# A change to a kernel

A Trainium2 kernel in raw Bass. Each change is traced through the code before it is run; then its result is given, and at the end why.

## The inputs

From the reference program:

~~~python
D_MODEL = 2048
BATCH = 1
SEQ = 256
DEPTH = 1
D_CONV = D_MODEL // 2
CONV_WIDTH = 3
N_HEADS = 16
N_KV_HEADS = 4
HEAD_DIM = 64
D_ATTN = N_HEADS * HEAD_DIM
D_KV = N_KV_HEADS * HEAD_DIM
WINDOW = 128
BLOCK = 128
ROPE_THETA = 10000.0
N_BRANCH = 2
D_FF = 5632
EPS = 1e-6
SPLIT_SIZES = (D_CONV, D_CONV, D_CONV, D_ATTN, D_KV, D_KV, D_MODEL, D_MODEL)
SPLIT_POINTS = tuple(int(p) for p in np.cumsum(SPLIT_SIZES)[:-1])
D_IN_PROJ = int(sum(SPLIT_SIZES))
D_MIX = D_MODEL
CONV_CH = D_MIX // 2
N_Q_HEADS = (D_MIX - CONV_CH) // HEAD_DIM
N_KV_HEADS_2 = 2
GQA_GROUP = N_Q_HEADS // N_KV_HEADS_2
ATTN_CH = N_Q_HEADS * HEAD_DIM
KV_CH = N_KV_HEADS_2 * HEAD_DIM
IN_COLS = 2 * CONV_CH + ATTN_CH + 2 * KV_CH
CONV_K = 31
ROT_DIM = HEAD_DIM // 4
ROPE_THETA_2 = 500000.0
N_KEYS = 128
N_EXPERTS = N_KEYS * N_KEYS
PEER_HEADS = 8
PEER_KEY_DIM = 256
PEER_HALF = PEER_KEY_DIM // 2
PEER_TOPK = 16
PEER_CHUNK = 128
_drawn_inputs = setup_inputs
def setup_inputs(seed=0):
    out = dict(first_inputs(seed))
    for name, value in second_inputs(seed + 1).items():
        if name != "x":
            out[name + "_2"] = value
    return out
def setup_inputs(seed=0):
    import zlib
    import numpy as np
    out = dict(_drawn_inputs(seed))
    spreads = {}
    factors = {'b_gate': 4.656,
     'sink_logits': 8.0,
     'norm1_g_2': 2.89,
     'conv_ln_g_2': 13.504,
     'conv_ln_b_2': 13.058,
     'q_norm_g_2': 7.602,
     'k_norm_g_2': 8.0,
     'attn_sinks_2': 164.902,
     'conv_dw_b_2': 6.001,
     'norm2_g_2': 5.788}
    for name, (base, spread) in spreads.items():
        noise = np.random.default_rng([zlib.crc32(name.encode()), seed]).standard_normal(out[name].shape)
        drawn = base * np.exp(spread * noise) if base else spread * noise
        out[name] = __import__('jax').numpy.asarray(drawn.astype(out[name].dtype))
    for name, factor in factors.items():
        out[name] = (out[name] * factor).astype(out[name].dtype)
    return out
~~~

## The kernel

This version passes the check below. Parts that the changes do not touch are left out, as marked.

~~~python
from contextlib import ExitStack
import numpy as np
import concourse.bass as bass
from concourse import mybir
F32 = mybir.dt.float32
F32R = mybir.dt.float32r
BF16 = mybir.dt.bfloat16
I32 = mybir.dt.int32
U32 = mybir.dt.uint32
ALU = mybir.AluOpType
ACT = mybir.ActivationFunctionType
AX = mybir.AxisListType
D = 2048
S = 256
# ... lines 15 to 18 left out
CONSTS = {}
PARAMS = {}
def _columns(table, sizes):
    at = 0
    for name, n in sizes:
# ... lines 24 to 40 stand in the diff
    put("mask1", np.where(np.abs(k - q) <= 128, 0.0, -1e30))
    put("mask2", np.where((k <= q) & (q - k < 128), 0.0, -1e30))
    inv = np.float32(10000.0) ** (-np.arange(32, dtype=np.float32) / np.float32(32))
    ang = (q.astype(np.float32) * inv[None, None, :]).astype(np.float32)
    put("cos", np.concatenate([np.cos(ang), np.cos(ang)], -1))
    put("sin", np.concatenate([-np.sin(ang), np.sin(ang)], -1))
    invf = np.float32(500000.0) ** (-np.arange(0, 16, 2, dtype=np.float32) / np.float32(16))
    put("invf", np.tile(invf, (128, 1)))
    put("iota", np.tile(np.arange(128), (128, 1)))
    return c
def transforms():
    n = 288
    def wave(f, s):
        ang = 2.0 * np.pi * ((np.asarray(f)[:, None] * np.asarray(s)[None, :]) % n) / n
        return np.cos(ang), -np.sin(ang)
    low, high, last = np.arange(128), np.arange(128, 144), np.arange(144, 145)
    def forward(s):
        (lr, li), (hr, hi), (er, _) = wave(low, s), wave(high, s), wave(last, s)
# ... lines 59 to 64 left out
    for t in range(2):
        lr, li, one, other, _, _ = forward(128 * t + np.arange(128))
        part("in")[:, 322 * t:322 * t + 322] = np.concatenate([lr, li, one, other]).T
    lr, li, _, _, same, cross = forward(30 - np.arange(31))
    part("weights")[0:31] = np.concatenate([lr, li, same, cross]).T
    lr, li, one, _, _, _ = forward(np.arange(256))
# ... lines 71 to 73 left out
    back[66, 2] = 1.0
    return d.astype(np.float32)
class Plan:
# ... lines 77 to 86 stand in the diff
    "res1": (0, 2, 2), "ffn_sum": (0, 1, 6), "ffn_spread": (1, 3, 0),
    "f": (0, 1, 2), "taps1": (0, 2, 4), "silu": (0, 1, 0), "glu": (0, 1, 2), "glu_half": (0, 1, 2),
    "d": (0, 0, 2), "dl": (0, 4, 4), "gains": (0, 0, 1), "rot": (0, 0, 3), "rot_sin": (0, 2, 2),
# ... lines 90 to 102 left out
PE_, ACT_, DVE_ = range(3)
TAKEN = {
    "q": ((DVE_, 7),), "kv": ((DVE_, 8), (ACT_, 2)), "ct": ((DVE_, 1),), "pr": ((DVE_, 1),), "cb": ((DVE_, 1),),
    "ga": ((DVE_, 2),), "ya": ((DVE_, 2),), "gt": ((DVE_, 2),), "yb": ((DVE_, 2),), "res1": ((DVE_, 2),),
    "f": ((DVE_, 1),), "d": ((DVE_, 2),), "dl": ((DVE_, 2),), "h2": ((DVE_, 2),), "q2": ((DVE_, 2),),
    "o2": ((DVE_, 2),), "o2_last": ((DVE_, 2),), "wq": ((ACT_, 2),), "wq_both": ((DVE_, 1),), "us": ((DVE_, 1),), "x": ((DVE_, 1),),
    "y": ((DVE_, 2),),
}
THIRDS = (range(0, 4), range(4, 8), range(8, 11))
def third_of(q):
    return next(n for n, th in enumerate(THIRDS) if q in th)
def plan():
    p = Plan()
    p.steps, p.units, p.unit_of = [], [], []
    p.pair, p.last, p.first, p.before, p.prior, p.previous = {}, {}, {}, {}, {}, {}
    p.bank, p.freed = {}, {}
    def emit(*step):
        p.steps.append(step)
# ... lines 121 to 160 left out
    def prepare(n):
        while divided[0] <= min(n, len(p.units) - 1):
            i = divided[0]
            divided[0] += 1
            land(i + NRAW - 1)
            emit("divide", i)
    background, beside, evacuations = [], [], []
# ... lines 168 to 183 left out
        for _ in range(n):
# ... lines 185 to 206 left out
    def product(step_, n, halfway=None):
# ... lines 208 to 214 left out
        both = step_[0] in ("f", "x", "us", "wq_both", "ct", "pr", "cb")
        for u in range(n):
# ... lines 217 to 220 left out
            prepare(len(p.unit_of) + look[0])
            emit("mm", len(p.unit_of))
            p.unit_of.append((step_, u, u == 0, u == n - 1))
# ... lines 224 to 229 left out
    turn = [0]
    holder = [None] * 4
    held = set()
    def spare(step_, r, *by):
        while turn[0] % 4 in held:
            turn[0] += 1
        i = turn[0] % 4
        turn[0] += 1
        p.bank[step_, r], p.freed[step_, r] = i, holder[i] or ()
        holder[i] = tuple((eng, of, k) for eng, of, k in by)
        return i
    def spare_two(step_, *by):
        turn[0] += turn[0] % 2
# ... lines 243 to 248 stand in the diff
        if s == 2:
            yield
        me = ("turn", s, g)
# ... lines 252 to 259 stand in the diff
            for g in range(2):
                me = ("att_q", n, t, g)
                spare(me, 0, (ACT_, me, 1))
                emit(*me)
                yield
            me = ("att_k", n, t)
            spare(me, 0, (DVE_, me, 1))
            emit(*me)
            yield
# ... lines 269 to 275 stand in the diff
            spare(me, 0, (DVE_, me, 1))
            if seen[qt] == 2:
                spare(me, 1, (ACT_, me, 1))
            emit(*me)
        def values(qt, half):
            me = ("att_value", n, qt, half)
            spare(me, 0, (DVE_, me, 1))
# ... lines 283 to 287 left out
        for qt in range(2):
            emit("att_sink", n, qt)
            yield
            emit("att_exp", n, qt, 0)
            yield
            emit("att_exp", n, qt, 1)
# ... lines 294 to 296 left out
            for g in range(4):
                if g < 2:
                    emit("att_exp", n, qt, g + 2)
# ... lines 300 to 313 left out
    def keep_busy(r):
        spare(("busy", r), 0, (PE_, ("busy", r), 1))
        emit("busy", r)
# ... lines 317 to 327 left out
    emit("ident")
# ... lines 329 to 332 left out
    emit("load", 2)
    land(4)
    emit("load", 3)
# ... lines 336 to 350 stand in the diff
        emit("q", g)
    product(("kv",), 8)
    emit("kv")
    background.append(attention(1, (2, 2)))
# ... lines 355 to 360 left out
    emit("gain", 0)
# ... lines 362 to 369 left out
    def mixed(js):
        for j in js:
            me = ("mix", j)
            for t in range(2):
                spare(me, t, (DVE_, me, t + 1))
# ... lines 375 to 524 left out
        me = ("n2_turn", q)
# ... lines 526 to 532 left out
    for _ in turned_scaled(0):
# ... lines 534 to 550 left out
        me = ("keys", g)
# ... lines 552 to 564 left out
        background.extend(choose(t, g) for t in range(2))
# ... lines 566 to 596 left out
        me = ("tables",)
# ... lines 598 to 682 left out
class Waits:
    def __init__(self, e):
        self.e, self.passed = e, {}
    def wait_ge(self, sem, value):
        if self.passed.get(id(sem), 0) < value:
            self.passed[id(sem)] = value
            self.e.wait_ge(sem, value)
# ... lines 690 to 692 left out
def _program(nc, a, out, ctx):
    PLAN = plan()
    UNIT, GROUP_OF, LAST, FIRST = PLAN.units, PLAN.unit_of, PLAN.last, PLAN.first
    def sem(name):
        return ctx.enter_context(nc.semaphore(name))
# ... lines 698 to 706 left out
    CONST = at("CONST", [128, N_CONST])
# ... lines 708 to 713 left out
    RES = at("RES", [128, 2, D])
    UN = at("UN", [128, 2, D])
    gb_at = base[0]
    GB = at("GB", [128, D])
# ... lines 718 to 720 left out
    XX = at("XX", [128, 16, 2, S], F32R)
    XH, XL = XX[:, :, 0, :], XX[:, :, 1, :]
# ... lines 723 to 777 left out
    PS = ctx.enter_context(nc.psum_tensor("PS", [128, 4096], F32))
    def bank(i):
        return PS[:, 512 * i:512 * i + 512]
    def const(name):
        o, n = CONSTS[name]
        return CONST[:, o:o + n]
    def par(name, i, n=1):
        o, _ = PARAMS[name]
        return PAR[:, o + i:o + i + n]
    ident = const("ident")
# ... lines 788 to 812 left out
    ATT = {
        1: (q_tok, k_tok, V1, QT, KT, RES[:].rearrange("p t (h k) -> p (t h) k", k=256),
            UN[:].rearrange("p t (h k) -> p t h k", k=128), const("mask1"), SINK[:, 0, :], 0, 4, (2, 2)),
        2: (Z2[:, :, 0:1024], KD2, V2, QT, KT2, UN[:].rearrange("p t (h k) -> p (t h) k", k=256), PT2,
            const("mask2"), SINK[:, 1, :], 8, 2, (1, 2)),
    }
    STATS = [[SM[:, o + 16 * j:o + 16 * j + 16] for j in range(5)] for o in (32, 112)]
# ... lines 820 to 838 left out
    def spare(step, r=0):
        return bank(4 + PLAN.bank[step, r])
    def dft(name):
        o, n = DFT[name]
        return DF[:, o:o + n]
# ... lines 844 to 850 stand in the diff
    l_aside = {(c, j): sem(f"l_aside{c}_{j}") for c in (3, 4) for j in range(4)}
    l_back = [sem(f"l_back{j}") for j in range(4)]
    l_pass = [sem(f"l_pass{i}") for i in range(2)]
    l_gates = sem("l_gates")
    l_x, l_ident, l_const, l_par, l_small, l_gb, l_gb1, l_bi, l_gb2, l_keys, l_out = [sem("l_" + n) for n in (
        "x", "ident", "const", "par", "small", "gb", "gb1", "bi", "gb2", "keys", "out")]
    def count(engine, step, k=None):
        return PLAN.start[step][engine] + (COUNTS[step[0]][engine] if k is None else k)
    def P(*step, k=None):
        return count(PE_, step, k)
    def A(*step, k=None):
        return count(ACT_, step, k)
    def V(*step, k=None):
        return count(DVE_, step, k)
    def until_free(step, r=0):
        return [((s_pe, s_act, s_dve)[eng], count(eng, of, k)) for eng, of, k in PLAN.freed[step, r]]
# ... lines 867 to 869 left out
    def multiplied(step, u=None):
# ... lines 871 to 876 left out
    s_half = {step: sem("s_half_" + step[0]) for step in HALVES}
    block = ctx.enter_context(nc.Block())
    @block.sync
    def sync(e):
        w = Waits(e)
# ... lines 882 to 891 stand in the diff
                name, g, u, n = UNIT[j]
                if j >= NRAW:
                    w.wait_ge(s_lo, j - NRAW + 1)
                e.dma_start(RAW[:, j % NRAW, 0:n], a[name][g, u]).then_inc(l_raw[j % NRAW], 16)
            elif kind == "gain" and k[0] == 0:
                w.wait_ge(s_dve, V("cb", 1, 1))
                e.dma_start(GB[:], a["norms"][1].partition_broadcast(128)).then_inc(l_gb, 16)
            elif kind == "again":
                w.wait_ge(s_pe, P("att_turn", 1, 1, 3))
                e.dma_start(RES[:], xin).then_inc(l_x, 16)
            elif kind == "gain" and k[0] == 1:
                w.wait_ge(s_dve, V("turn_mul", 1, 3))
                e.dma_start(GB[:], a["norms"][2].partition_broadcast(128)).then_inc(l_gb, 16)
            elif kind == "gain":
                w.wait_ge(s_dve, V("mix", 3))
                e.dma_start(GB1[:], a["norms"][3].partition_broadcast(128)).then_inc(l_gb1, 16)
# ... lines 908 to 928 left out
            elif kind == "store":
                c = slice(512 * k[0], 512 * k[0] + 512)
                for t in range(2):
                    w.wait_ge(s_dve, V("y", 7, k[0], k=t + 1))
                    e.dma_start(out[128 * t:128 * t + 128, c], RES[:, t, c]).then_inc(l_out, 16)
        w.wait_ge(l_out, 128)
    @block.gpsimd
    def gpsimd(e):
        w = Waits(e)
        for step in PLAN.steps:
            kind, *k = step
# ... lines 940 to 946 stand in the diff
                e.dma_start(QKG[:, 0, :], a["qkg"][0].partition_broadcast(128)).then_inc(l_small, 16)
                e.dma_start(QKG[:, 1, :], a["qkg"][1].partition_broadcast(128)).then_inc(l_small, 16)
                e.dma_start(POSI[:], a["pos"]).then_inc(l_small, 16)
            elif kind == "gate_row":
# ... lines 951 to 955 left out
                e.dma_start(BG[j % 2][:], a["b_gate"][512 * j:512 * j + 512].partition_broadcast(128)).then_inc(
                    l_row[j % 2], 16)
            elif kind == "bias":
                w.wait_ge(s_mm, multiplied(LAST_DOWN))
                e.dma_start(BI, a["b_qkv_2"].partition_broadcast(128)).then_inc(l_bi, 16)
# ... lines 961 to 964 left out
            elif kind == "row2":
# ... lines 966 to 968 left out
                e.dma_start(BR, a["b_conv_2"][512 * n:512 * n + 512].partition_broadcast(128)).then_inc(l_row2, 16)
# ... lines 970 to 972 left out
            elif kind == "keys_in":
                w.wait_ge(s_pe, P("ln_turn", 1))
                e.dma_start(GB[:], a["norms"][4].partition_broadcast(128)).then_inc(l_gb2, 16)
# ... lines 976 to 978 left out
    def tensor(e):
        w = Waits(e)
# ... lines 981 to 987 stand in the diff
                w.wait_ge(s_dve, V("att_value", 1, 1, 1))
            elif kind == "res1":
                w.wait_ge(s_dve, V("mix", j))
            elif kind == "f":
                w.wait_ge(s_dve, V("turn", 1, j))
# ... lines 993 to 995 left out
            elif kind in ("h2", "q2"):
                w.wait_ge(s_dve, V("turn", 2, j))
# ... lines 998 to 1064 left out
        for step in PLAN.steps:
# ... lines 1066 to 1068 left out
            elif kind == "busy":
                w.wait_ge(l_ident, 16)
                for s, n in until_free(step):
                    w.wait_ge(s, n)
                for _ in range(12):
                    m = e.matmul(spare(step)[:, 0:128], ident, ident, start=True, stop=True, skip_group_check=True)
                m.then_inc(s_pe, 1)
            elif kind in ("turn", "n2_turn"):
                q = k[-1]
                for t in range(2):
                    w.wait_ge(s_dve, V(*(("turn_mul", *k) if kind == "turn" else ("n2_mul", q)), k=t + 1))
                    for s, n in until_free(step, t):
                        w.wait_ge(s, n)
# ... lines 1082 to 1087 stand in the diff
                w.wait_ge(s_dve, V("yb", j))
                for t in range(2):
                    for s, n in until_free(step, t):
                        w.wait_ge(s, n)
                    for i in range(4):
                        c = 128 * (4 * j + i)
                        m = e.transpose(spare(step, t)[:, 128 * i:128 * i + 128], GAT[:, t, c:c + 128], ident)
                    m.then_inc(s_pe, 1)
            elif kind in ("first_spread", "ffn_spread"):
                w.wait_ge(s_act, A(kind, k=2))
                for s, n in until_free(step):
                    w.wait_ge(s, n)
                for t in range(2):
                    m = e.matmul(spare(step)[:, 128 * t:128 * t + 128], const("mean"), RD[:, t, :], start=True,
                                 stop=True, skip_group_check=True)
                m.then_inc(s_pe, 1)
            elif kind in ("att_q", "att_k"):
                q_in, k_in, nkv = ATT[k[0]][0], ATT[k[0]][1], ATT[k[0]][10]
                w.wait_ge(s_dve, V("kv") if k[0] == 1 else V("hn6", 1))
                for s, n in until_free(step):
                    w.wait_ge(s, n)
                b = spare(step)
                if kind == "att_q":
                    for j in range(4):
                        c = 128 * (4 * k[2] + j)
                        m = e.transpose(b[:, 128 * j:128 * j + 128], q_in[:, k[1], c:c + 128], ident)
# ... lines 1114 to 1117 left out
            elif kind == "att_score":
                a_, qt, g = k
                _, _, _, qc, kc, _, _, _, _, _, nkv, seen = ATT[a_]
                n_k = 128 * seen[qt]
                w.wait_ge(s_act, A("att_q", a_, 1, 1))
                w.wait_ge(s_dve, V("att_k", a_, 1))
# ... lines 1124 to 1133 left out
            elif kind in ("att_turn", "att_turn_one"):
                a_, qt, g = k
                sc, seen = ATT[a_][5], ATT[a_][11]
# ... lines 1137 to 1144 left out
            elif kind == "att_value":
                a_, qt, half = k
                _, _, v_tok, _, _, _, pt, _, _, _, nkv, seen = ATT[a_]
                per = 8 // nkv
                w.wait_ge(s_act, A("kv") if a_ == 1 else A("hn0", 1))
                turned = "att_turn" if seen[qt] == 2 else "att_turn_one"
                w.wait_ge(s_dve, V(turned, a_, qt, 2 * half + 1))
                if seen[qt] == 2:
                    w.wait_ge(s_act, A(turned, a_, qt, 2 * half + 1))
# ... lines 1154 to 1267 left out
    def scalar(e):
        w = Waits(e)
        def copy(dst, src, scale=None):
            return e.activation(dst, src, ACT.Copy) if scale is None else e.activation(dst, src, ACT.Copy, scale=scale)
        for step in PLAN.steps:
            kind, *k = step
            if kind == "divide":
# ... lines 1275 to 1279 left out
                copy(HI[:, i % NHI, 0:n], RAW[:, i % NRAW, 0:n]).then_inc(s_hi, 1)
# ... lines 1281 to 1285 left out
            elif kind in ("turn", "n2_turn"):
                q = k[-1]
                if kind == "n2_turn":
                    w.wait_ge(s_mm, multiplied(("h2", 3)))
                elif k[0]:
                    w.wait_ge(s_mm, multiplied(("gt", 3) if k[0] == 1 else ("f", 10, 1, 1)))
# ... lines 1292 to 1297 stand in the diff
                w.wait_ge(l_xq[g], 16)
                for t in range(2):
                    e.activation(junk0[:, t, c], RES[:, t, c], ACT.Square, accum_out=SSQ[:, t, g:g + 1]).then_inc(s_act, 1)
# ... lines 1301 to 1309 left out
            elif kind in ("first_spread", "ffn_spread"):
                if kind == "first_spread":
                    w.wait_ge(l_const, 16)
# ... lines 1313 to 1315 left out
                for t in range(2):
                    copy(RD[:, t, :], ident, y1[:, t:t + 1]).then_inc(s_act, 1)
                w.wait_ge(s_pe, P(kind))
                copy(RS[:], spare(step)[:, 0:S], 1024.0).then_inc(s_act, 1)
            elif kind == "kv":
                w.wait_ge(s_dve, V("first_sum"))
                for t in range(2):
                    w.wait_ge(s_mm, multiplied(step))
                    w.wait_ge(s_dve, V("kv", k=3 + 5 * t))
                    copy(V1[:, t, :], banks(step)[t][:, 256:512], SM[:, 12 + t:13 + t]).then_inc(s_act, 1)
            elif kind == "att_q":
                a_, t, g = k
                w.wait_ge(s_pe, P(*step))
                copy(ATT[a_][3][:, 4 * g:4 * g + 4, 128 * t:128 * t + 128], four(spare(step)), 0.125).then_inc(s_act, 1)
# ... lines 1330 to 1333 left out
            elif kind == "att_exp":
                a_, qt, g = k
                sc, n = ATT[a_][5], 128 * ATT[a_][11][qt]
                _, ng, _, rsum, _ = STATS[qt]
                w.wait_ge(s_dve, V("att_sink", a_, qt, k=2))
# ... lines 1339 to 1341 left out
            elif kind == "att_div":
                a_, qt, g = k
                sc, n = ATT[a_][5], 128 * ATT[a_][11][qt]
                rd = STATS[qt][4]
                w.wait_ge(s_dve, V("att_exp", a_, qt, g))
                for h in range(4 * g, 4 * g + 4):
                    copy(sc[:, h, 0:n], sc[:, h, 0:n], rd[:, h:h + 1]).then_inc(s_act, 1)
            elif kind == "att_turn":
# ... lines 1350 to 1352 left out
                w.wait_ge(s_dve, V("att_k", a_, 1))
                w.wait_ge(s_pe, P(*step, k=2))
                copy(ATT[a_][6][:, 1, 4 * g:4 * g + 4, :], four(spare(step, 1))).then_inc(s_act, 1)
# ... lines 1356 to 1363 left out
            elif kind == "cw":
# ... lines 1365 to 1367 left out
                for c in range(4):
                    copy(CT[:, c, :], PR[:, c, :], par("cw1", 3 * (4 * half + c) + 1)).then_inc(s_act, 1)
            elif kind in ("ct", "pr", "cb"):
# ... lines 1371 to 1374 left out
                copy(BF[:], halves(step)[:, :, 1, :]).then_inc(s_act, 1)
                if kind == "cb":
# ... lines 1377 to 1379 left out
                    copy(FH[:, n:n + 2, :], CT[:, 2 * i:2 * i + 2, :]).then_inc(s_act, 1)
# ... lines 1381 to 1386 left out
            elif kind == "mix":
# ... lines 1388 to 1390 left out
                for t in range(2):
                    w.wait_ge(s_pe, P(*step, k=t + 1))
                    copy(FH[:, n:n + 4, 128 * t:128 * t + 128], four(spare(step, t))).then_inc(s_act, 1)
# ... lines 1394 to 1402 left out
            elif kind in ("f", "x", "us", "wq_both"):
# ... lines 1404 to 1413 left out
                copy(BF[:] if kind == "f" else BP[:], halves(step)[:, :, 1, :]).then_inc(s_act, 1)
# ... lines 1415 to 1427 left out
            elif kind == "glu":
# ... lines 1429 to 1431 left out
                copy(blocks(FH, q - THIRDS[n][0]), GV[q % 2][:]).then_inc(s_act, 1)
            elif kind == "glu_half":
# ... lines 1434 to 1436 left out
                copy(blocks(FH, q - THIRDS[2][0])[:, 2 * b:2 * b + 2], GV[q % 2][:, 2 * b:2 * b + 2]).then_inc(s_act, 1)
            elif kind == "dl":
                g = k[1]
                c = slice(512 * g, 512 * g + 512)
                for t in range(2):
# ... lines 1442 to 1444 left out
                    e.activation(JUNK[:, t, :], RES[:, t, c], ACT.Square, accum_out=SSQ[:, t, g:g + 1]).then_inc(s_act, 1)
# ... lines 1446 to 1519 left out
            elif kind == "keys":
                g, = k
                w.wait_ge(s_dve, V("att_value", 2, 1, 1))
                for t in range(2):
                    w.wait_ge(s_pe, P("keys", g, k=t + 1))
                    copy(SUB[:, t, 4 * g:4 * g + 4, :], four(spare(step, t))).then_inc(s_act, 1)
# ... lines 1526 to 1530 left out
            elif kind == "gates_out":
# ... lines 1532 to 1536 left out
                for i in range(2):
                    copy(GM[i][:, :, 8 * blk:8 * blk + 8], src[:, 16 * i:16 * i + 16]).then_inc(s_act, 1)
                if blk >= 2:
                    w.wait_ge(l_pass[blk % 2], 16 * (blk // 2))
                copy(PASS[:, blk % 2].rearrange("p i (k s) -> p (i k) s", s=8), src[:, 32:64]).then_inc(s_act, 1)
# ... lines 1542 to 1546 left out
            elif kind == "first_mul":
# ... lines 1548 to 1550 left out
                copy(blocks(GM[0], j), blocks(UF, j)).then_inc(s_act, 1)
            elif kind == "second_mul":
                j, = k
                w.wait_ge(s_dve, V("second_mul", j, k=1))
                copy(blocks(FH, j), HB[:]).then_inc(s_act, 1)
            elif kind == "split_up":
# ... lines 1557 to 1559 left out
                copy(blocks(FH, j), blocks(GM[2] if c == 0 else GM[0], j)).then_inc(s_act, 1)
            elif kind == "split_aside":
# ... lines 1562 to 1564 left out
                copy(blocks(FH, j), HB[:]).then_inc(s_act, 1)
# ... lines 1566 to 1571 left out
            elif kind == "weigh":
# ... lines 1573 to 1575 left out
                copy(blocks(FH, j), HB[:]).then_inc(s_act, 1)
    @block.vector
    def vector(e):
# ... lines 1579 to 1581 left out
        def rstd(step, n, ss, inv_n, v, y):
            e.tensor_scalar(v, ss, inv_n, EPS, ALU.mult, ALU.add).then_inc(s_dve, 1)
# ... lines 1584 to 1590 left out
            e.scalar_tensor_tensor(out=y, in0=ss, scalar=1.5, in1=y, op0=ALU.add, op1=ALU.mult).then_inc(s_dve, 1)
        def rope(step, n, dst, src, t, nh, before):
# ... lines 1593 to 1603 left out
            e.tensor_tensor(dst, dst, z, ALU.add).then_inc(s_dve, 1)
        def taps(step, n, dst, src, name, c):
            e.scalar_tensor_tensor(out=dst[:, 1:S], in0=src[:, 0:S - 1], scalar=par(name, 3 * c), in1=dst[:, 1:S],
                                   op0=ALU.mult, op1=ALU.add).then_inc(s_dve, 1)
            w.wait_ge(s_dve, V(*step, k=n + 1))
            e.scalar_tensor_tensor(out=dst[:, 0:S - 1], in0=src[:, 1:S], scalar=par(name, 3 * c + 2),
                                   in1=dst[:, 0:S - 1], op0=ALU.mult, op1=ALU.add).then_inc(s_dve, 1)
# ... lines 1611 to 1614 left out
        NEG = -3.0e38
        def best(step, n, v, idx, s):
# ... lines 1617 to 1620 left out
            e.match_replace(s, v[:, 0:8], s, NEG).then_inc(s_dve, 1)
# ... lines 1622 to 1632 left out
        def candidates(step, n, h):
            sh = [128, 16, 16]
            e.tensor_tensor(CAND[:, h], v16[:, 32 * h:32 * h + 16].unsqueeze(2).to_broadcast(sh),
                            v16[:, 32 * h + 16:32 * h + 32].unsqueeze(1).to_broadcast(sh), ALU.add).then_inc(s_dve, 1)
# ... lines 1637 to 1639 left out
        def pick(step, n, t, g, side, op, bits):
# ... lines 1641 to 1646 left out
            e.tensor_tensor(CANE[:], first16.unsqueeze(1).to_broadcast([128, 16, 16, 2]),
                            which.rearrange("p (q j) -> p q j", j=2).unsqueeze(2).to_broadcast([128, 16, 16, 2]),
                            ALU.is_equal).then_inc(s_dve, 1)
            w.wait_ge(s_dve, V(*step, k=n + 3))
            for h in range(2):
                e.tensor_tensor(c5[:, h], c5[:, h], f5[:, h, side].unsqueeze(1).to_broadcast([128, 8, 16, 2]),
                                ALU.mult).then_inc(s_dve, 1)
            w.wait_ge(s_dve, V(*step, k=n + 5))
            e.tensor_reduce(half.rearrange("p (q j) -> p q j", j=2), CANE[:].rearrange("p q m j -> p q j m"), AX.X,
                            ALU.add).then_inc(s_dve, 1)
# ... lines 1657 to 1664 left out
        for step in PLAN.steps:
# ... lines 1666 to 1671 left out
            elif kind == "one":
                e.memset(SM[:, 24:25], 1.0).then_inc(s_dve, 1)
            elif kind == "turn_mul":
# ... lines 1675 to 1684 stand in the diff
                else:
                    w.wait_ge(s_act, A("dl", 2, g))
                    w.wait_ge(s_dve, V("gains"))
                    w.wait_ge(s_dve, V("dl", 2, g))
                for t in range(2):
                    e.tensor_tensor(UN[:, t, c], RES[:, t, c], gb[:, c], ALU.mult).then_inc(s_dve, 1)
            elif kind in ("turn", "n2_turn"):
                q = k[-1]
                for t in range(2):
# ... lines 1694 to 1699 stand in the diff
                w.wait_ge(s_dve, V(kind, k=1))
                rstd(step, 1, ss1, 1.0 / D, v1, y1)
            elif kind == "first_cos":
                w.wait_ge(l_const, 16)
                w.wait_ge(s_dve, V("first_sum"))
                for i, name in enumerate(("cos", "sin")):
                    raw = const(name).rearrange("p (t c) -> p t c", t=2)
                    for t in range(2):
                        e.tensor_scalar(CSY[:, i, t, :], raw[:, t, :], y1[:, t:t + 1], None,
                                        ALU.mult).then_inc(s_dve, 1)
            elif kind == "first_spread":
                w.wait_ge(s_act, A("first_spread"))
# ... lines 1712 to 1718 stand in the diff
                    rope(step, 4 * t, q_tok[:, t, 512 * g:512 * g + 512].rearrange("p (h d) -> p h d", d=64),
                         banks(step)[t].rearrange("p (h d) -> p h d", d=64), t, 8,
                         V("q", g, k=4) if t else V("q", 0) if g else 0)
# ... lines 1722 to 1729 left out
            elif kind == "att_k":
                a_, t = k
                nkv = ATT[a_][10]
                w.wait_ge(s_pe, P(*step))
                e.tensor_copy(ATT[a_][4][:, 0:nkv, 128 * t:128 * t + 128],
                              spare(step)[:, 0:128 * nkv].rearrange("p (k s) -> p k s", k=nkv)).then_inc(s_dve, 1)
# ... lines 1736 to 1742 stand in the diff
                    w.wait_ge(s_pe, P(turned, a_, 0, g))
                elif a_ == 1:
# ... lines 1745 to 1756 stand in the diff
                sink = ATT[a_][8]
                w.wait_ge(l_small, 80)
                w.wait_ge(s_dve, V("att_score", a_, qt, 3))
                e.tensor_tensor(mx, mx, sink, ALU.max).then_inc(s_dve, 1)
                w.wait_ge(s_dve, V(*step, k=1))
                e.tensor_scalar(ng, mx, -1.0, None, ALU.mult).then_inc(s_dve, 1)
                e.tensor_tensor(es, sink, mx, ALU.subtract).then_inc(s_dve, 1)
            elif kind == "att_exp":
                a_, qt, g = k
                _, _, es, rsum, rd = STATS[qt]
                c = slice(4 * g, 4 * g + 4)
                w.wait_ge(s_act, A("att_sink", a_, qt))
                w.wait_ge(s_act, A(*step))
                e.tensor_tensor(rd[:, c], rsum[:, c], es[:, c], ALU.add).then_inc(s_dve, 1)
# ... lines 1771 to 1784 left out
            elif kind in ("ct", "pr", "cb"):
# ... lines 1786 to 1788 left out
                e.tensor_tensor(BF[:], halves(step)[:, :, 0, :], BF[:], ALU.add).then_inc(s_dve, 1)
                if kind == "ct":
# ... lines 1791 to 1796 left out
                    e.tensor_tensor(CT[:, c, :], BF[:], RR[:].unsqueeze(1).to_broadcast([128, 2, S]), ALU.mult).then_inc(s_dve, 1)
# ... lines 1798 to 1808 left out
            elif kind == "cw":
# ... lines 1810 to 1814 left out
                e.tensor_tensor(CT, CT, RS[:].unsqueeze(1).to_broadcast([128, 4, S]), ALU.mult).then_inc(s_dve, 1)
            elif kind in ("ga", "gt"):
# ... lines 1817 to 1821 left out
                for t in range(2):
                    e.scalar_tensor_tensor(out=dst[:, t, :], in0=banks(step)[t], scalar=y1[:, t:t + 1], in1=BG[j % 2][:],
                                           op0=ALU.mult, op1=ALU.add).then_inc(s_dve, 1)
# ... lines 1825 to 1831 left out
            elif kind == "yb":
# ... lines 1833 to 1841 left out
                e.tensor_tensor(d, d, GT[:], ALU.add).then_inc(s_dve, 1)
# ... lines 1843 to 1849 left out
            elif kind in ("res1", "d", "dl", "o2", "o2_last", "y"):
# ... lines 1851 to 1856 left out
                for t in range(2):
# ... lines 1858 to 1861 left out
                    e.tensor_tensor(RES[:, t, c], banks(step)[t], RES[:, t, c], ALU.add).then_inc(s_dve, 1)
                if kind == "dl":
                    w.wait_ge(l_gb, 32)
                    w.wait_ge(s_pe, P("turn", 1, 3))
                    w.wait_ge(s_dve, V("dl", 2, g, k=2))
                    for t in range(2):
                        e.tensor_tensor(UN[:, t, c], RES[:, t, c], GB[:, c], ALU.mult).then_inc(s_dve, 1)
            elif kind == "f":
# ... lines 1870 to 1872 left out
                e.tensor_tensor(z, halves(step)[:, :, 0, :], BF[:], ALU.add).then_inc(s_dve, 1)
                w.wait_ge(s_act, A("ffn_spread"))
                w.wait_ge(s_dve, V(*step, k=1))
                e.tensor_tensor(z, z, RS[:].unsqueeze(1).to_broadcast([128, 2, S]), ALU.mult).then_inc(s_dve, 1)
            elif kind == "x":
                c, j, _ = k
                w.wait_ge(s_act, A(*step))
                w.wait_ge(s_dve, V("weigh", c, j - 1) if j else V("weigh", c - 1, 3) if c > 5 else V("split_aside", 4, 3))
                e.tensor_tensor(HB[:, 2 * k[2]:2 * k[2] + 2, :], halves(step)[:, :, 0, :], BP[:],
                                ALU.add).then_inc(s_dve, 1)
            elif kind == "wq_both":
# ... lines 1884 to 1887 left out
                e.tensor_tensor(QH[g % 2][:, 2 * i:2 * i + 2, :], halves(step)[:, :, 0, :], BP[:], ALU.add).then_inc(s_dve, 1)
            elif kind == "us":
# ... lines 1890 to 1895 left out
                e.tensor_tensor(UPS[c][:, 4 * j + 2 * i:4 * j + 2 * i + 2, :], halves(step)[:, :, 0, :],
                                BP[:], ALU.add).then_inc(s_dve, 1)
# ... lines 1898 to 2055 left out
            elif kind == "ln_mean":
                w.wait_ge(s_act, A("conv_out", 3))
                e.tensor_reduce(lmu, LSUM, AX.X, ALU.add).then_inc(s_dve, 1)
# ... lines 2059 to 2071 left out
            elif kind == "n2_mul":
                w.wait_ge(l_gb2, 16)
                w.wait_ge(s_dve, V("n2_sum"))
                for t in range(2):
                    scaled(UN, y1, GB, k[0], t).then_inc(s_dve, 1)
# ... lines 2077 to 2080 left out
            elif kind == "cand0":
                t, g = k
                w.wait_ge(s_dve, V("best", t, g, 3))
                e.tensor_copy(twice, i16.unsqueeze(2).to_broadcast([128, 64, 2])).then_inc(s_dve, 1)
                e.tensor_copy(first16, const("iota")[:, 0:16].unsqueeze(2).to_broadcast([128, 16, 2])).then_inc(s_dve, 1)
# ... lines 2086 to 2088 left out
            elif kind == "pick0":
# ... lines 2090 to 2093 left out
                e.tensor_tensor(dd, v2, v2[:, :, 0:1].to_broadcast([128, 2, 16]), ALU.subtract).then_inc(s_dve, 1)
# ... lines 2095 to 2098 left out
            elif kind == "gate":
# ... lines 2100 to 2102 left out
                e.tensor_reduce(sm, dd, AX.X, ALU.add).then_inc(s_dve, 1)
# ... lines 2104 to 2106 left out
                e.tensor_tensor(dd, dd, sm.unsqueeze(2).to_broadcast([128, 2, 16]), ALU.mult).then_inc(s_dve, 1)
            elif kind == "tables":
                w.wait_ge(s_pe, P("tables"))
                e.tensor_copy(KEYS2[:], const("iota").unsqueeze(2).to_broadcast([128, 128, 2])).then_inc(s_dve, 1)
                for t in range(2):
# ... lines 2112 to 2118 left out
                    e.tensor_tensor(r1, pairs_of(b[:, 0:128]), tg[0], ALU.subtract).then_inc(s_dve, 1)
# ... lines 2120 to 2122 left out
                    e.tensor_tensor(r2, r1, tg[1], ALU.subtract).then_inc(s_dve, 1)
                    w.wait_ge(s_dve, V("tables", k=n + 5))
                    e.tensor_copy(tg[2], r2).then_inc(s_dve, 1)
            elif kind == "onehot":
# ... lines 2127 to 2135 left out
                e.tensor_tensor(OH2[:, i], KEYS2[:].unsqueeze(1).to_broadcast([128, 4, 128, 2]),
                                second.to_broadcast([128, 4, 128, 2]), ALU.is_equal).then_inc(s_dve, 1)
                e.tensor_tensor(eq[:, i], KEYS2[:, 32 * r:32 * r + keys, :].unsqueeze(1).to_broadcast([128, 4, keys, 2]),
                                first.to_broadcast([128, 4, keys, 2]), ALU.is_equal).then_inc(s_dve, 1)
                w.wait_ge(s_dve, V("onehot", r, blk, k=2))
                e.tensor_tensor(goh[:, i], eq[:, i].unsqueeze(2).to_broadcast([128, 4, 3, keys, 2]),
                                TG[:, qs].unsqueeze(3).to_broadcast([128, 4, 3, keys, 2]), ALU.mult).then_inc(s_dve, 1)
            elif kind == "gates_side":
# ... lines 2144 to 2148 left out
                for i in range(2):
                    e.tensor_reduce(GM[PLACE[2 * r + i]][:, :, 8 * blk:8 * blk + 8], src[:, 16 * i:16 * i + 16], AX.X,
                                    ALU.add).then_inc(s_dve, 1)
# ... lines 2152 to 2203 left out
def _columns_of(v):
    v = v.reshape(v.shape[:-1] + (v.shape[-1] // 128, 128))
    return np.moveaxis(np.moveaxis(v, -1, 0), -1, 1).reshape(128, -1)
def kernel(**inputs):
    import concourse.bacc as _bacc
    from concourse.bass_utils import run_bass_kernel_spmd as _run
    g = {k: np.asarray(v) for k, v in inputs.items()}
# ... lines 2211 to 2217 stand in the diff
        "dft": transforms(),
        "conv_w": g["conv_dw_w_2"],
        "conv_b": g["conv_dw_b_2"].reshape(1, 1024),
        "b_conv_2": g["b_in_2"][:2048].reshape(2, 4, 256).transpose(1, 0, 2).reshape(-1),
        "norms": np.stack([g["norm_mix_g"][0], g["norm_ffn_g"][0], g["norm_final_g"], g["norm1_g_2"],
# ... lines 2223 to 2257 left out
~~~

## The check

Each version is built for the chip and then run in the instruction-level simulator with its race detector on. The run must end, and the outputs must be finite and agree with the reference within bounds. A version can fail by a data race, a semaphore race, a deadlock, NaN or inf, wrong values, a read of memory that it has not written, or a refusal by the build. The simulator fills memory that was never written with NaN and refuses most reads of bytes that still belong to an earlier tile. The race detector takes semaphore waits and drains, with what follows from them, as order. Queue order serves between TensorE's matmuls and transposes, except in the row-tile case below; on another engine it does not order a compute instruction's write after an earlier compute instruction's read, whatever the distance. It also counts as data races, when nothing orders them, two engines on one PSUM bank and 32-partition quadrant, reads included; two matmuls from different row tiles of one tiling mode into one bank and quadrant; and two Pool instructions in which different Q7 cores both read or both write the same 16 partitions, the cores being counted from each operand's start partition. A wait on an engine's compute instruction covers its earlier compute instructions. Most reads of SBUF or PSUM bytes last written under another tensor's name are refused, padding included.

## Change 1, to the kernel above

~~~diff
--- before.py
+++ after.py
@@ -24,17 +24,18 @@
         table[name] = (at, n)
         at += n
     return at
-N_CONST = _columns(CONSTS, [("ident", 128), ("mean", 128), ("mask1", 512), ("mask2", 512), ("cos", 128),
+N_CONST = _columns(CONSTS, [("ident", 128), ("gain", 16), ("mean", 128), ("mask1", 512), ("mask2", 512), ("cos", 128),
                             ("sin", 128), ("invf", 8), ("iota", 128)])
 N_PARAM = _columns(PARAMS, [("cw1", 24), ("fw", 264), ("fb", 88), ("lng", 8), ("lnb", 8)])
 DFT = {}
 N_DFT = _columns(DFT, [("in", 644), ("weights", 322), ("out", 768)])
-def constants():
+def constants(gain):
     c = np.zeros((128, N_CONST), np.float32)
     def put(name, a):
         at, n = CONSTS[name]
         c[:, at:at + n] = np.asarray(a, np.float32).reshape(128, n)
     put("ident", np.eye(128))
+    put("gain", _columns_of(gain))
     put("mean", np.full((128, 128), 1.0 / 1024))
     q = np.arange(256).reshape(2, 128).T[:, :, None]
     k = np.arange(256)[None, None, :]
@@ -77,10 +78,10 @@
     pass
 COUNTS = {
     "one": (0, 0, 1), "root": (0, 1, 0), "busy": (1, 0, 0),
-    "turn_mul": (0, 0, 2), "turn": (2, 2, 2),
+    "turn_mul": (0, 0, 2), "turn": (2, 2, 2), "first_turn": (2, 4, 4),
     "first_sq": (0, 2, 0), "first_sum": (0, 1, 6), "first_cos": (0, 0, 4), "first_spread": (1, 3, 1),
     "q": (0, 0, 8), "kv": (0, 2, 10),
-    "att_q": (1, 1, 0), "att_k": (1, 0, 1), "att_score": (2, 0, 3), "att_sink": (0, 1, 3), "att_exp": (0, 4, 2),
+    "att_q": (1, 1, 0), "att_k": (1, 0, 1), "att_score": (2, 0, 4), "att_sink": (0, 1, 3), "att_exp": (0, 4, 2),
     "att_div": (0, 4, 0), "att_turn": (2, 1, 1), "att_turn_one": (1, 0, 1), "att_value": (1, 1, 1),
     "ct": (0, 1, 2), "pr": (0, 1, 2), "cw": (0, 4, 9), "cb": (0, 2, 3),
     "ga": (0, 2, 2), "ya": (0, 0, 2), "gt": (0, 2, 2), "yb": (0, 0, 3), "mix": (2, 2, 2),
@@ -243,6 +244,14 @@
         i = spare(step_, 0, *by)
         i2 = spare(step_, 1, *by)
         assert i % 2 == 0 and i2 == i + 1
+    def first_turned(g):
+        me = ("first_turn", g)
+        for r in range(2):
+            spare(me, r, (DVE_, me, 2 * r + 2))
+        emit(*me)
+        if g:
+            emit("first_sq", g)
+        yield
     def turned(s, g):
         emit("turn_mul", s, g)
         yield
@@ -252,8 +261,6 @@
         for t in range(2):
             spare(me, t, (DVE_, me, t + 1))
         emit(*me)
-        if s == 0 and g:
-            emit("first_sq", g)
         yield
     def attention(n, seen):
         for t in range(2):
@@ -269,7 +276,7 @@
         def score(qt, g):
             me = ("att_score", n, qt, g)
             for r in range(2):
-                spare(me, r, (DVE_, me, r + 1))
+                spare(me, r, (DVE_, me, 2 * r + 2))
             emit(*me)
         def turn_over(qt, g):
             me = ("att_turn" if seen[qt] == 2 else "att_turn_one", n, qt, g)
@@ -336,15 +343,13 @@
     emit("small")
     emit("one")
     emit("root", 0)
-    quarters = [turned(0, q) for q in range(4)]
     keep_busy(0)
-    for _ in quarters[0]:
+    keep_busy(1)
+    for _ in first_turned(0):
         pass
-    keep_busy(1)
     prepare(1)
     emit("first_sq", 0)
-    next(quarters[1])
-    beside.extend(quarters[1:])
+    beside.extend(first_turned(q) for q in range(1, 4))
     beside.append(first_scale())
     for g in range(2):
         product(("q", g), 8)
@@ -844,7 +849,6 @@
     s_hi, s_lo, s_mm = sem("s_hi"), sem("s_lo"), sem("s_mm")
     s_pe, s_act, s_dve = sem("s_pe_step"), sem("s_act_step"), sem("s_dve_step")
     l_xq = [sem(f"l_x{q}") for q in range(4)]
-    l_gq = [sem(f"l_g{q}") for q in range(4)]
     l_row = [sem(f"l_row{i}") for i in range(2)]
     l_dft, l_cw, l_cb, l_row2 = sem("l_dft"), sem("l_cw"), sem("l_cb"), sem("l_row2")
     l_raw = [sem(f"l_raw{i}") for i in range(NRAW)]
@@ -882,10 +886,9 @@
         for step in PLAN.steps:
             kind, *k = step
             if kind == "ident":
-                e.dma_start(CONST[:, 0:128], a["consts"][:, 0:128]).then_inc(l_ident, 16)
+                e.dma_start(CONST[:, 0:144], a["consts"][:, 0:144]).then_inc(l_ident, 16)
             elif kind == "load":
                 c = slice(512 * k[0], 512 * k[0] + 512)
-                e.dma_start(GB[:, c], a["norms"][0, c].partition_broadcast(128)).then_inc(l_gq[k[0]], 16)
                 e.dma_start(RES[:, :, c], xin[:, :, c]).then_inc(l_xq[k[0]], 16)
             elif kind == "land":
                 j, = k
@@ -940,7 +943,7 @@
             if kind == "small":
                 for q in range(4):
                     w.wait_ge(l_xq[q], 16)
-                e.dma_start(CONST[:, 128:N_CONST], a["consts"][:, 128:N_CONST]).then_inc(l_const, 16)
+                e.dma_start(CONST[:, 144:N_CONST], a["consts"][:, 144:N_CONST]).then_inc(l_const, 16)
                 e.dma_start(PAR[:], a["params"]).then_inc(l_par, 16)
                 e.dma_start(SINK[:, 0, :], a["sinks"][0].partition_broadcast(128)).then_inc(l_small, 16)
                 e.dma_start(SINK[:, 1, :], a["sinks"][1].partition_broadcast(128)).then_inc(l_small, 16)
@@ -981,7 +984,7 @@
         def operand_ready(step, k):
             kind, j = step[0], k // 4
             if kind in ("q", "kv", "ct", "pr", "cb", "ga", "gt"):
-                w.wait_ge(s_dve, V("turn", 0, j))
+                w.wait_ge(s_dve, V("first_turn", j, k=2 * (k % 4 // 2) + 2))
             elif kind == "ya":
                 w.wait_ge(s_dve, V("cb", j - 2, k % 4 // 2))
             elif kind == "yb":
@@ -1082,6 +1085,19 @@
                     for j in range(4):
                         c = 128 * (4 * q + j)
                         m = e.transpose(spare(step, t)[:, 128 * j:128 * j + 128], UN[:, t, c:c + 128], ident)
+                    m.then_inc(s_pe, 1)
+            elif kind == "first_turn":
+                q, = k
+                w.wait_ge(l_ident, 16)
+                w.wait_ge(l_xq[q], 16)
+                for r in range(2):
+                    for s, n in until_free(step, r):
+                        w.wait_ge(s, n)
+                    for i in range(2):
+                        c = 128 * (4 * q + 2 * r + i)
+                        for t in range(2):
+                            o = 256 * i + 128 * t
+                            m = e.transpose(spare(step, r)[:, o:o + 128], RES[:, t, c:c + 128], ident)
                     m.then_inc(s_pe, 1)
             elif kind == "mix":
                 j, = k
@@ -1292,6 +1308,14 @@
                 for t in range(2):
                     w.wait_ge(s_pe, P(*step, k=t + 1))
                     copy(XH[:, 4 * q:4 * q + 4, 128 * t:128 * t + 128], four(spare(step, t))).then_inc(s_act, 1)
+            elif kind == "first_turn":
+                q, = k
+                w.wait_ge(l_ident, 16)
+                for i in range(4):
+                    c = 4 * q + i
+                    w.wait_ge(s_pe, P(*step, k=i // 2 + 1))
+                    copy(XH[:, c, :], spare(step, i // 2)[:, 256 * (i % 2):256 * (i % 2) + 256],
+                         const("gain")[:, c:c + 1]).then_inc(s_act, 1)
             elif kind == "first_sq":
                 g, = k
                 c = slice(512 * g, 512 * g + 512)
@@ -1675,10 +1699,7 @@
                 s, g = k
                 c = slice(512 * g, 512 * g + 512)
                 gb = GB1 if s == 2 else GB
-                if s == 0:
-                    w.wait_ge(l_xq[g], 16)
-                    w.wait_ge(l_gq[g], 16)
-                elif s == 1:
+                if s == 1:
                     w.wait_ge(s_pe, P("att_value", 1, 1, 1))
                     w.wait_ge(l_gb, 16)
                     w.wait_ge(s_dve, V("res1", g))
@@ -1694,6 +1715,15 @@
                     h, l = (z[:, 4 * q:4 * q + 4, 128 * t:128 * t + 128] for z in (XH, XL))
                     w.wait_ge(s_act, A(*step, k=t + 1))
                     rest(l, four(spare(step, t)), h).then_inc(s_dve, 1)
+            elif kind == "first_turn":
+                q, = k
+                w.wait_ge(l_ident, 16)
+                for i in range(4):
+                    c = 4 * q + i
+                    w.wait_ge(s_act, A(*step, k=i + 1))
+                    e.scalar_tensor_tensor(out=XL[:, c, :], in0=spare(step, i // 2)[:, 256 * (i % 2):256 * (i % 2) + 256],
+                                           scalar=const("gain")[:, c:c + 1], in1=XH[:, c, :].bitcast(F32),
+                                           op0=ALU.mult, op1=ALU.subtract).then_inc(s_dve, 1)
             elif kind in ("first_sum", "ffn_sum", "n2_sum"):
                 w.wait_ge(s_act, {"first_sum": A("first_sq", 3), "ffn_sum": A("res1", 3), "n2_sum": A("o2_last", 3)}[kind])
                 e.tensor_reduce(ss1, SSQ[:, :, 0:4], AX.X, ALU.add).then_inc(s_dve, 1)
@@ -1712,7 +1742,7 @@
                 e.tensor_tensor(RR[:], RS[:], RS[:], ALU.mult).then_inc(s_dve, 1)
             elif kind == "q":
                 g, = k
-                w.wait_ge(s_pe, P("turn", 0, 3))
+                w.wait_ge(s_dve, V("first_turn", 3))
                 w.wait_ge(s_dve, V("first_cos"))
                 w.wait_ge(s_mm, multiplied(step))
                 for t in range(2):
@@ -1736,7 +1766,6 @@
             elif kind == "att_score":
                 a_, qt, g = k
                 sc, mask, n = ATT[a_][5], ATT[a_][7], 128 * ATT[a_][11][qt]
-                s4 = sc.rearrange("p (h r) k -> p h r k", r=2)
                 mx = STATS[qt][0]
                 if qt:
                     turned = "att_turn" if ATT[a_][11][0] == 2 else "att_turn_one"
@@ -1745,12 +1774,10 @@
                     w.wait_ge(s_act, A("first_sq", 3))
                 for r in range(2):
                     w.wait_ge(s_pe, P(*step, k=r + 1))
-                    e.tensor_tensor(s4[:, 2 * g:2 * g + 2, r, 0:n],
-                                    spare(step, r)[:, 0:2 * n].rearrange("p (h k) -> p h k", k=n),
-                                    mask[:, 256 * qt:256 * qt + n].unsqueeze(1).to_broadcast([128, 2, n]),
-                                    ALU.add).then_inc(s_dve, 1)
-                w.wait_ge(s_dve, V(*step, k=2))
-                e.tensor_reduce(mx[:, 4 * g:4 * g + 4], sc[:, 4 * g:4 * g + 4, 0:n], AX.X, ALU.max).then_inc(s_dve, 1)
+                    for j in range(2):
+                        h = 4 * g + 2 * j + r
+                        e.tensor_tensor_reduce(sc[:, h, 0:n], spare(step, r)[:, n * j:n * j + n], mask[:, 256 * qt:256 * qt + n],
+                                               1.0, NEG, ALU.add, ALU.max, mx[:, h:h + 1]).then_inc(s_dve, 1)
             elif kind == "att_sink":
                 a_, qt = k
                 mx, ng, es = STATS[qt][0:3]
@@ -2211,7 +2238,7 @@
     w2 = g["w_in_2"]
     d = {
         "x": g["x"].reshape(S, D),
-        "consts": constants(),
+        "consts": constants(g["norm_mix_g"][0]),
         "params": np.concatenate([
             _columns_of(g["conv_a_w"][0]), _columns_of(g["ffn_conv_w"][0]), _columns_of(g["ffn_conv_b"][0]),
             _columns_of(g["conv_ln_g_2"]), _columns_of(g["conv_ln_b_2"])], axis=1),
~~~

### Trace

1. The diff, hunk by hunk.
 - `CONSTS`: a 16-column `gain` at 128..143, filled by `put("gain", _columns_of(gain))`.
 - `COUNTS`: new `"first_turn": (2, 4, 4)`; `att_score` DVE count goes 3 -> 4.
 - Plan: `first_turned(g)` takes two spare banks; `turned` loses its s == 0 case; `score` frees its banks at DVE counts 2 and 4; the opening order changes.
 - `l_gq` is gone, with its four GB loads.
 - DMAs of CONST are split at 144 instead of 128.
 - `operand_ready`: waits on `V("first_turn", j, k=...)`.
 - PE, ACT and DVE get a `first_turn` branch: RES -> spare banks -> XH and XL.
 - `turn_mul` loses s == 0; `q` waits on `V("first_turn", 3)`.
 - `att_score`: four `tensor_tensor_reduce` replace two adds and a reduce.
 - Host: `constants(g["norm_mix_g"][0])`.

2. Gain table. `_columns_of` on a 2048 vector reshapes to (16, 128), moves the last axis to the front, and gives (128, 16) with element [p, c] = gain[128c + p]. After the transpose of RES columns 128c.., partition p of chunk c is channel 128c + p. `const("gain")[:, c:c + 1]` is therefore the right per-partition factor. `CONST[:, 0:144]` carries ident and gain under `l_ident`, and both new consumers wait `l_ident` for 16. The rest, 144..N_CONST, arrives under `l_const`. No gap and no overlap. The growth is 64 bytes per partition.

3. Counts of `first_turn`. PE: one increment for each r, so 2. ACT: i = 0..3, so 4. DVE: 4. All match `(2, 4, 4)`. For `att_score`, r in 2 times j in 2 gives 4, which matches `(2, 0, 4)`. `att_sink` waits for the full count of `("att_score", a_, qt, 3)`, so every `mx` column has landed.

4. Plan order and banks. busy 0 takes spare 0, busy 1 takes spare 1, first_turn 0 takes spares 2 and 3, and first_turn 1 would take 0 and 1 if nothing else comes between. `(DVE_, me, 2 * r + 2)`: bank r = 0 is read by DVE i = 0, 1 and freed at 2; r = 1 by i = 2, 3 and freed at 4. Could PE overwrite a bank that ACT still reads? DVE i waits `A(*step, k=i + 1)`, so DVE count 2 implies ACT count 2. Closed. No cycle is seen: PE waits only for loads and freed banks, ACT for PE, DVE for ACT.

5. PE branch. For q = 0: r = 0, i = 0 transposes columns 0..127 of t = 0 and t = 1 to offsets 0 and 128; i = 1 uses columns 128..255 and offsets 256 and 384. r = 1 does chunks 2 and 3 in the other bank. The last trip, q = 3, r = 1, i = 1, uses c = 128 * 15 = 1920, within 2048. Each chunk fills 256 columns, and the readers take `256 * (i % 2)` onward. The layout agrees. RES is covered by `l_xq[q]`.

6. ACT against DVE on the PSUM banks. ACT runs
 `w.wait_ge(s_pe, P(*step, k=i // 2 + 1))` then `copy(XH[:, c, :], spare(step, i // 2)[...]...)`.
 DVE runs `w.wait_ge(s_act, A(*step, k=i + 1))` then a `scalar_tensor_tensor` whose `in0` is `spare(step, i // 2)[...]`.
 Trips for q = 0, with spare 2 (bank 6) for r = 0 and spare 3 (bank 7) for r = 1:
 - ACT i = 0: waits PE 1, reads bank 6 columns 0..255, increments to 1.
 - ACT i = 1: waits PE 1 again (already passed), reads bank 6 columns 256..511.
 - DVE i = 0: waits ACT 1, reads bank 6 columns 0..255.
 Is anything placed between ACT i = 1 and DVE i = 0? ACT i = 1 has no wait on `s_dve`, and DVE i = 0 asks only for ACT count 1, not 2. They are unordered, and both cover all 128 partitions of bank 6. The columns are disjoint, but that gives no protection: the Trainium skill's PSUM page says that two different engines on one bank and quadrant collide, ScalarE read with VectorE read included, also at disjoint columns. The same pair recurs at i = 2/3 in bank 7: DVE i = 2 waits ACT 3 while ACT i = 3 reads bank 7.

7. Did the replaced code have this pair? In `turn`, ACT t reads the whole of `spare(step, t)` in one copy, and DVE t waits `k=t + 1`. The next ACT copy goes to the other bank. There one bank had one ACT read, finished before DVE began. The new branch gives one bank two ACT reads, and the second is unprotected. For q = 1..3 the form is identical, whichever banks are drawn.

8. XH and XL into the matmuls. `k=2 * (k % 4 // 2) + 2` gives 2 for chunks 4j, 4j+1 and 4 for 4j+2, 4j+3. DVE count 2 means XL of i = 0, 1 is written, and ACT's XH through DVE's own waits. The last chunk, 15, needs count 4 of j = 3. The operands are covered. XH is rounded from gain * x, and XL holds gain * x minus XH, the same split as before.

9. RES reuse. `att_score` of attention 1 writes RES (`ATT[1][5]`). New readers of RES are the PE transposes. The DVE write waits `P(*step, k=r + 1)`, a PE count later than all first_turn steps, and also follows `A("first_sq", 3)` in its branch. Closed. UN is no longer written by the first stage, so its later writers lose a predecessor rather than gain one.

10. GB. Its first load is now `gain` 0 after `V("cb", 1, 1)`; the s == 1 `turn_mul` waits `l_gb` 16. The only printed readers of the dropped load, `turn_mul` with s == 0, are gone with the `l_gq` waits. References to `("turn", 0, ...)` in lines left out cannot be checked.

11. `att_score`. Old head index: `s4[:, 2g + j, r]` is head 4g + 2j + r, equal to the new `h`. PSUM slice `n*j..n*j+n` is the old second axis. in0 is PSUM and in1 is SBUF, so only one tensor input comes from PSUM. `NEG` is defined above the loop, and -3.0e38 lies below the -1e30 masks. Removing the `k=2` wait is sound, since the separate reduce that needed it is gone. Only DVE reads these banks, after PE's increment, so no collision arises here. The accumulator columns of `mx` are disjoint for each h.

12. Weighing. Layout, counts, gain data, bank release and the attention rewrite hold in the printed lines. The fault is step 6: ACT's copy of the second chunk and DVE's subtraction of the first chunk read the same PSUM bank with no order between them. It is present in each of the four first_turn steps on every schedule, at the start of the kernel, before any output could be wrong. The check counts reads by two engines on one bank and quadrant as a data race. The forecast is a report of a PSUM bank conflict between ScalarE and VectorE in `first_turn`.

Verdict before the run: it fails with a data race (chance of passing: 4 in 100).

### Result

The version failed with a data race.

~~~text
PsumBankConflict: PSUM bank conflict (core 0): DVE READ(PS) and the earlier Activation READ(PS) both use PSUM bank 6, partitions 0-31, and nothing orders them: the earlier instruction is Activation instruction #3 and engine DVE is only synchronized with Activation instructions through #2.
Prior Instruction I-21192 : ACT Activation out=[dt.float32r@XX_62_set+512:[[8192, 128], [1, 256]]] in=[dt.float32@PS_set+3328:[[4096, 128], [1, 256]], 0, dt.float32@CONST_49_set+129:[[1688, 128], [1, 1]], 0] func=ActivationFunctionType.Copy  update:S[s_act_step]++1
Current Instruction I-25711 : DVE TensorScalarPtr wait:S[s_act_step]>=2 out=[dt.float32r@XX_62_set+256:[[8192, 128], [1, 256]]] in=[dt.float32@PS_set+3072:[[4096, 128], [1, 256]], dt.float32@CONST_49_set+128:[[1688, 128], [1, 1]], dt.float32@XX_62_set:[[8192, 128], [1, 256]]] op0=AluOpType.mult reverse0=False op1=AluOpType.subtract reverse1=False apply_transpose=False is_tensor_scalar_addr=False is_scalar_tensor_tensor=True is_tensor_tensor_scan=False negate_second_output=False  update:S[s_dve_step]++1
~~~

## Trying a fix

Step 6 found this. `PS_set+3328` is ACT's read for i = 1, instruction #3, in bank 6; `PS_set+3072` is DVE's for i = 0. Its wait, `s_act_step` >= 2, covers `root` and ACT i = 0 only. DVE must wait for both reads of each bank.

~~~diff
--- before.py
+++ after.py
@@ -1721,5 +1721,5 @@
                 for i in range(4):
                     c = 4 * q + i
-                    w.wait_ge(s_act, A(*step, k=i + 1))
+                    w.wait_ge(s_act, A(*step, k=2 * (i // 2) + 2))
                     e.scalar_tensor_tensor(out=XL[:, c, :], in0=spare(step, i // 2)[:, 256 * (i % 2):256 * (i % 2) + 256],
                                            scalar=const("gain")[:, c:c + 1], in1=XH[:, c, :].bitcast(F32),
~~~

DVE i = 0 and 1 now wait for ACT count 2, i = 2 and 3 for count 4, so no ACT read of a bank remains when DVE reads it. ACT waits only for PE there, so no cycle arises, and all increments stay as they were. The remaining risk is a fault that this early stop hid, in the rewritten `att_score` or in left-out users of RES or UN; the printed orders look sound. Chance of passing: 83 in 100.

The patched version passed the check.

The run confirms that one changed wait closes the conflict and that the check finds no second fault behind it; the patched version was not run on a chip. The patch cures the fault and gives up only the overlap of DVE i = 0 with ACT i = 1, and of 2 with 3. The forecast's "ACT waits only for PE there" is false: that branch also has `w.wait_ge(l_ident, 16)`, still no wait on DVE.

## Why change 1 failed

The rule stands in the check and in the Trainium skill's PSUM page: ScalarE and VectorE reads collide on one bank and quadrant, disjoint columns included, with error 1004 and mostly wrong data. In the replaced `turn`, one ACT copy read each whole bank before DVE's `A(*step, k=t + 1)` passed. A chip would be harmed wherever the reads overlap in time, which is likely here; not run.

The trace in hindsight. The forecast was right, and step 6 decided it. Step 4's spare 2, which is bank 6 in step 6, agrees with the run. Step 4 is false where it has ACT wait only for PE and DVE only for ACT: both branches also wait for `l_ident`, a load, so its finding of no cycle is untouched. Step 9 leans on the plan order of attention after the first turns, partly left out, and step 7 on the helpers `four` and `rest`, which are not printed. Step 10's open doubt about unprinted waits on `("turn", 0, ...)` is answered by the run, if `PLAN.start`, whose filling is left out, holds only emitted steps: the plan no longer emits such a step for `count` to look up, yet the version was built and reached the simulator. The patched version keeps the `att_score` rewrite and the gain columns, so steps 2 and 11 stand within the check.

To carry over. When ScalarE and VectorE both access one PSUM bank and quadrant, check that each access of the one is ordered before or after each access of the other, reads and disjoint columns included. Letting VectorE's first read wait for the last ScalarE copy, as here, is one way; the order may also run the other way, or the accesses may use different banks.
